# A change to a kernel

A Trainium2 kernel in Tile. Each change is traced through the code before it is run; then its result is given, and at the end why.

## The inputs

From the reference program:

~~~python
D_MODEL = 1024
BATCH = 1
SEQ = 1024
DEPTH = 2
GRID_W = 64
CTX_LEN = 256
N_EVEN = (DEPTH + 1) // 2
N_ODD = DEPTH // 2
NORM_EPS = 1e-6
ROPE_BASE = 10000.0
RET_HEADS = 8
RET_HD = 64
RET_W = RET_HEADS * RET_HD
RET_CHUNK = 128
RWKV_HEADS = 8
RWKV_HD = 64
RWKV_W = RWKV_HEADS * RWKV_HD
DECAY_LORA = 64
A_LORA = 64
RWKV_GN_EPS = 64e-5
HY_W = 512
HY_ORDER = 2
HY_BANDS = 16
HY_EMB = 1 + 2 * HY_BANDS
HY_FFN = 64
HY_SHORT = 3
HY_TARGET = 1e-2
HY_FAST_PCT = 0.3
HY_SLOW_PCT = 1.5
NA_HEADS = 8
NA_HD = 64
NA_W = NA_HEADS * NA_HD
NA_WIN_R = 8
NA_WIN_C = 16
E_RQ = 0
E_RK = RET_W
E_RV = 2 * RET_W
E_RZ = 3 * RET_W
E_WZ = 4 * RET_W
E_SHIFT = E_WZ + RWKV_W
SHIFT_W = 3 * RWKV_W + 2 * DECAY_LORA + 2 * A_LORA
EVEN_IN = E_SHIFT + SHIFT_W
S_K = RWKV_W
S_V = 2 * RWKV_W
S_WD = 3 * RWKV_W
S_AD = S_WD + 2 * DECAY_LORA
O_HZ = 3 * HY_W
O_NQ = 4 * HY_W
O_NK = O_NQ + NA_W
O_NV = O_NK + NA_W
O_NZ = O_NV + NA_W
ODD_IN = O_NZ + NA_W
F32 = jnp.float32
~~~

The reference program's inputs, by name, type and shape:

~~~text
x: float32 [1, 1024, 1024]
c: float32 [1, 1024]
ctx: float32 [1, 256, 1024]
c_ctx: float32 [1024]
ada_w: float32 [2, 1024, 3072]
ada_b: float32 [2, 3072]
norm_w: float32 [2, 1024]
final_norm_w: float32 [1024]
even_w_in: float32 [1, 1024, 4352]
even_w_out: float32 [1, 1024, 1024]
ret_decay: float32 [1, 2, 8]
rw_mu: float32 [1, 1792]
rw_w0: float32 [1, 2, 512]
rw_w2: float32 [1, 2, 64, 512]
rw_a0: float32 [1, 2, 512]
rw_a2: float32 [1, 2, 64, 512]
rw_kk: float32 [1, 512]
rw_ka: float32 [1, 512]
rw_rk: float32 [1, 8, 64]
rw_ln_w: float32 [1, 512]
rw_ln_b: float32 [1, 512]
odd_w_in: float32 [1, 1024, 4096]
odd_w_out: float32 [1, 1024, 1024]
hy_conv_w: float32 [1, 3, 1536]
hy_conv_b: float32 [1, 1536]
hy_w1: float32 [1, 33, 64]
hy_b1: float32 [1, 64]
hy_f1: float32 [1, 64]
hy_w2: float32 [1, 64, 64]
hy_b2: float32 [1, 64]
hy_f2: float32 [1, 64]
hy_w3: float32 [1, 64, 2048]
hy_bias: float32 [1, 2, 512]
na_rpb: float32 [1, 8, 15, 31]
~~~

## The kernel

This version passes the check below. Parts that the changes do not touch are left out, as marked.

~~~python
import math
from contextlib import ExitStack
import numpy as np
import concourse.bass as bass
import concourse.tile as tile
from concourse import mybir
F32 = mybir.dt.float32
F32R = mybir.dt.float32r
I32 = mybir.dt.int32
AF = mybir.ActivationFunctionType
ALU = mybir.AluOpType
AX = mybir.AxisListType
PSUM = bass.MemoryType.PSUM
DRAM = bass.MemoryType.DRAM
P = 128
DM = 1024
SEQ = 1024
CTX = 256
TOK = CTX + SEQ
NTT = TOK // P
# ... lines 21 to 33 left out
NCOL = _o
# ... lines 35 to 42 left out
def host_constants():
# ... lines 44 to 55 left out
    tt = np.arange(SEQ)
# ... lines 57 to 60 left out
    rope = np.concatenate([cos, cos, -sin, sin], 1).reshape(8, P, 128).transpose(1, 0, 2)
    return {"cst": cst, "rope": np.ascontiguousarray(rope, dtype=f), "eyel": eye_lanes(),
            **dft_constants(), **hyena_constants()}
def dft_constants():
# ... lines 65 to 83 left out
    for b in range(2):
        for k in range(8):
            F = np.zeros((2, 8, 2, 8))
            G = np.zeros((2, 8, 2, 8))
# ... lines 88 to 125 left out
    hi, lo = math.log(1e-2) / 0.3, math.log(1e-2) / 1.5
# ... lines 127 to 129 left out
def na_bias_layout(rpb):
# ... lines 131 to 133 left out
    for rb in range(2):
        for cc, (c0, kc0) in enumerate(((0, 0), (16, 8), (48, 32))):
# ... lines 136 to 139 left out
            rs, cs = np.clip(r - 4, 0, 8), np.clip(c - 8, 0, 48)
# ... lines 141 to 144 left out
def host_layout(I):
    z = np.zeros(P, np.asarray(I["c"]).dtype)
    cols = np.concatenate([
# ... lines 148 to 172 left out
class K:
    def __init__(self, tc, ins, stack):
        self.tc, self.nc, self.i, self.stack = tc, tc.nc, ins, stack
        self.dr = stack.enter_context(tc.tile_pool(name="dr", bufs=1, space=DRAM))
        self.cp = stack.enter_context(tc.tile_pool(name="cp", bufs=1, reuse_waits="tile"))
        nc = self.nc
        self.cols = self.cp.tile([P, NCOL], F32, name="cols")
        nc.sync.dma_start(self.cols, ins["cols"])
        self.cst = self.cp.tile([P, NCST], F32, name="cst")
        nc.sync.dma_start(self.cst, ins["cst"])
        self.ident = self.k("ident")
# ... lines 184 to 186 left out
    def k(self, name):
        o, w = KOFF[name]
        return self.cst[:, o:o + w]
# ... lines 190 to 208 left out
        nc.scalar.activation(sc, cc, AF.Tanh, scale=0.5)
# ... lines 210 to 212 left out
    def ada(self, layer, pool, psp, wtag="aw", wbufs=2):
# ... lines 214 to 218 left out
        for blk in range(6):
# ... lines 220 to 225 left out
            if blk < 4:
                nc.vector.tensor_copy(rows, ps[0:2, :])
                pt = psp.tile([P, 4, 2], F32, name="adat", tag="mm")
# ... lines 229 to 234 left out
            else:
                c0 = (blk - 4) * 512
# ... lines 237 to 256 left out
    def modT(self, xns, t0, nhi, nlo, mc, v, pool, psp):
        nc = self.nc
        n = len(xns) * P
        for k in range(8):
# ... lines 261 to 267 left out
            nc.vector.tensor_scalar(tmp[:, :n], ps[:, :n], sc, sh, op0=ALU.mult, op1=ALU.add)
            nc.vector.tensor_tensor(lo, tmp[:, :n], hi.bitcast(F32), op=ALU.subtract)
    def wsplit(self, src, c0s, n, pool, tag="w", bufs=2, lo_eng=None):
        nc = self.nc
        hi = pool.tile([P, 8, n], F32R, name=tag + "hi", tag=tag + "hi", bufs=bufs)
        lo = pool.tile([P, 8, n], F32R, name=tag + "lo", tag=tag + "lo", bufs=bufs)
        w = n // len(c0s)
        for kk in (0, 4):
            raw = pool.tile([P, 4, n], F32, name=tag + "raw", tag=tag + "raw", bufs=2)
            for j, c0 in enumerate(c0s):
                nc.sync.dma_start(raw[:, :, j * w:(j + 1) * w],
                                  src.rearrange("(k p) n -> p k n", p=P)[:, kk:kk + 4, c0:c0 + w])
            nc.scalar.activation(hi[:, kk:kk + 4], raw, AF.Copy)
            (lo_eng or nc.gpsimd).tensor_tensor(lo[:, kk:kk + 4], raw, hi[:, kk:kk + 4].bitcast(F32), op=ALU.subtract)
        return hi, lo
    def mm3(self, ps, lh, ll, rh, rl, nk=8, start=True, stop=True):
        nc = self.nc
        n = 0
        for k in range(nk):
            for a, b in ((lh(k), rh(k)), (lh(k), rl(k)), (ll(k), rh(k))):
                nc.tensor.matmul(ps, a, b, start=start and n == 0, stop=stop and n == 3 * nk - 1)
                n += 1
def phase_a(s, D):
    nc, tc, i = s.nc, s.tc, s.i
    with ExitStack() as st:
        np_ = st.enter_context(tc.tile_pool(name="a_n", bufs=1, reuse_waits="tile"))
        nhi = np_.tile([P, 8, TOK], F32R, name="nhi")
        nlo = np_.tile([P, 8, TOK], F32R, name="nlo")
        psp = st.enter_context(tc.tile_pool(name="a_ps", bufs=4, reuse_waits="tile", space=PSUM))
        with ExitStack() as s0:
            pl = s0.enter_context(tc.tile_pool(name="a_in", bufs=2, reuse_waits="tile"))
# ... lines 299 to 301 left out
            for t0, nt, v in ((0, 2, 1), (2, 4, 0), (6, 4, 0)):
                xns = []
                for t in range(t0, t0 + nt):
                    xt = pl.tile([P, DM], F32, name="xt", tag="xt", bufs=3)
                    src = i["ctx"][t * P:(t + 1) * P, :] if t < 2 else i["x"][(t - 2) * P:(t - 1) * P, :]
                    nc.sync.dma_start(xt, src)
                    ss = pl.tile([P, 1], F32, name="ss", tag="ss", bufs=6)
                    xn = pl.tile([P, DM], F32, name="xn", tag="xn", bufs=5)
                    nc.scalar.activation(xn, xt, AF.Square, accum_out=ss)
                    nc.vector.tensor_scalar(ss, ss, 1.0 / DM, EPS, op0=ALU.mult, op1=ALU.add)
                    r = s.rsqrt(pl, ss, 1, "rs")
# ... lines 313 to 318 stand in the diff
        def chan(hi, lo, sub, evict):
            for b0, bn in NB:
                ps = psp.tile([P, 512], F32, name="mmps", tag="mm")
                w = slice(sub * P, (sub + 1) * P)
                s.mm3(ps[:, :bn], lambda k: hi[:, k, w], lambda k: lo[:, k, w],
                      lambda k: nhi[:, k, b0:b0 + bn], lambda k: nlo[:, k, b0:b0 + bn])
                evict(ps[:, :bn], b0, bn)
        def bsum(src, evict, mat="bones"):
            for b0, bn in NB:
                ps = psp.tile([P, 512], F32, name="bsps", tag="mm")
                nc.tensor.matmul(ps[:, :bn], s.k(mat), src[:, b0:b0 + bn], start=True, stop=True)
                evict(ps[:, :bn], b0, bn)
# ... lines 331 to 334 left out
        nc.vector.tensor_scalar(om, mu, -1.0, 1.0, op0=ALU.mult, op1=ALU.add)
        with ExitStack() as s1:
            wk = s1.enter_context(tc.tile_pool(name="a_wk", bufs=2, reuse_waits="tile"))
            def shift_tile(hi, lo, sub, ch):
                U = wk.tile([P, TOK + 3], F32, name="U", tag="U", bufs=2)
                S = wk.tile([P, TOK], F32, name="S", tag="S", bufs=3)
                for z in (0, CTX + 1, TOK + 2):
                    nc.gpsimd.memset(U[:, z:z + 1], 0.0)
                def evict(ps, b0, bn):
                    nc.scalar.activation(S[:, b0:b0 + bn], ps, AF.Identity, scale=om[:, ch:ch + 1])
                    if b0 == 0:
                        nc.vector.tensor_copy(U[:, 1:CTX + 1], ps[:, :CTX])
                        nc.vector.tensor_copy(U[:, CTX + 2:bn + 2], ps[:, CTX:bn])
                    else:
                        nc.vector.tensor_copy(U[:, b0 + 2:b0 + bn + 2], ps)
                chan(hi, lo, sub, evict)
                T = wk.tile([P, TOK], F32, name="T", tag="T", bufs=2)
                nc.gpsimd.tensor_tensor(T[:, :CTX], U[:, 0:CTX], U[:, 2:CTX + 2], op=ALU.add)
                nc.gpsimd.tensor_tensor(T[:, CTX:], U[:, CTX + 1:TOK + 1], U[:, CTX + 3:TOK + 3], op=ALU.add)
                nc.vector.scalar_tensor_tensor(S, T, hm[:, ch:ch + 1], S, op0=ALU.mult, op1=ALU.add)
                return S
            for u in range(2):
                hi, lo = s.wsplit(W, [2560 + 512 + u * 256], 256, wp)
                for sub in range(2):
                    p = 2 * u + sub
                    S = shift_tile(hi, lo, sub, 4 + p)
                    nc.sync.dma_start(D["kkr"][:, p, 0, :], S)
                    sq = wk.tile([P, TOK], F32, name="sq", tag="T", bufs=2)
                    nc.scalar.activation(sq, S, AF.Square, scale=s.c("kkw", p))
                    rn = wk.tile([P, TOK], F32, name="rn", tag="rn", bufs=2)
                    bsum(sq, lambda ps, b0, bn: nc.vector.tensor_scalar(rn[:, b0:b0 + bn], ps, 1e-24, None,
                                                                        op0=ALU.max))
                    nc.scalar.activation(rn, rn, AF.Sqrt, scale=4.0)
                    nc.vector.reciprocal(rn, rn)
                    nc.vector.scalar_tensor_tensor(rn, S, s.c("kkw", p), rn, op0=ALU.mult, op1=ALU.mult)
                    nc.sync.dma_start(D["kkr"][:, p, 1, :], rn)
            for nm, base, cb in (("r", 2560, 0), ("v", 2560 + 1024, 8)):
                for u in range(2):
                    hi, lo = s.wsplit(W, [base + u * 256], 256, wp)
                    for sub in range(2):
                        S = shift_tile(hi, lo, sub, cb + 2 * u + sub)
                        nc.sync.dma_start(D["v"][:, 2 * u + sub, :] if nm == "v" else D["kkr"][:, 2 * u + sub, 2, :], S)
            hi, lo = s.wsplit(W, [2560 + 1536], 256, wp)
            S = shift_tile(hi, lo, 0, 12)
            nc.scalar.activation(S, S, AF.Tanh)
# ... lines 380 to 436 stand in the diff
        nc, i = s.nc, s.i
        rd = i["ret_decay"]
        lg = pool.tile([P, 2, 8], F32, name="lg")
        nc.sync.dma_start(lg, bass.AP(tensor=rd.tensor, offset=rd.offset, ap=[[0, P], [8, 2], [1, 8]]))
        lgs = pool.tile([P, 8], F32, name="lgs")
        for d in range(2):
            nc.sync.dma_start(lgs[d * 64:(d + 1) * 64], bass.AP(tensor=rd.tensor, offset=rd.offset + 8 * d,
                                                               ap=[[0, 64], [1, 8]]))
        for t in (lg, lgs):
            nc.scalar.activation(t, t, AF.Exp)
            nc.vector.tensor_scalar(t, t, -1.0, None, op0=ALU.mult)
        self.gch = pool.tile([P, 8], F32, name="gch")
        nc.scalar.activation(self.gch, lgs, AF.Exp, scale=128.0)
        self.kdec = pool.tile([P, 8, 2], F32, name="kdec")
        for d in range(2):
            nc.scalar.activation(self.kdec[:, :, d], lg[:, d, :], AF.Exp, scale=s.k("kd")[:, d:d + 1])
        nc.vector.tensor_scalar(self.kdec, self.kdec, 0.125, None, op0=ALU.mult)
        self.eps = pool.tile([P, 1], F32, name="reps")
        nc.vector.memset(self.eps, EPS)
        self.lg, self.lgs = lg, lgs
# ... lines 457 to 464 stand in the diff
            hh = 2 * p + h
            a = wk.tile([P, P], F32, name="da", tag="da", bufs=1)
            nc.scalar.activation(Dm[:, h, :], s.k("dp"), AF.Exp, scale=self.lg[:, 0, hh:hh + 1])
            nc.scalar.activation(a, s.k("dn"), AF.Exp, scale=self.lg[:, 1, hh:hh + 1])
            nc.gpsimd.tensor_tensor(Dm[:, h, :], Dm[:, h, :], s.k("ge"), op=ALU.mult)
            nc.gpsimd.tensor_tensor(a, a, s.k("le"), op=ALU.mult)
            nc.gpsimd.tensor_tensor(Dm[:, h, :], Dm[:, h, :], a, op=ALU.add)
# ... lines 472 to 492 stand in the diff
            if n in bnext:
                nc.vector.tensor_copy(SS[hi, bnext[n]], ps[hi])
        gb = self.gch[:, 2 * p:2 * p + 2, None].to_broadcast([P, 2, 64])
        for k in range(NTT - 1):
            for sl, a, b in ((lo, k, k + 1), (hi, border[k], border[k + 1])):
                t = wk.tile([P, 2, 64], F32, name="st", tag="st", bufs=2)
# ... lines 499 to 507 stand in the diff
                nc.tensor.transpose(qp[:, h, :], qk[:, a:a + 2].rearrange("p a d -> p (a d)"), s.ident)
            qT = wk.tile([P, 3, P], F32, name="qT", tag="qT", bufs=2)
            qD = wk.tile([P, 2, P], F32, name="qD", tag="qD", bufs=2)
            nc.scalar.activation(qT, qp, AF.Copy)
            nc.vector.tensor_tensor(qD, qp[:, 0:2, :], QD, op=ALU.mult)
            sT = wk.tile([P, 2, P], F32, name="sT", tag="sT", bufs=2)
            for h in range(2):
                r = slice(h * 64, h * 64 + 64)
                sp = psp.tile([P, P], F32, name="rsp", tag="mm")
                nc.tensor.matmul(sp, qT[r, 2, :], qT[r, h, :], start=True, stop=True)
                nc.vector.tensor_tensor(sT[:, h, :], sp, Dm[:, h, :], op=ALU.mult)
            yp = psp.tile([P, P], F32, name="ryp", tag="mm")
# ... lines 520 to 539 stand in the diff
def nat_block(d, g):
    return g if d == 0 else (1 - g if g < 2 else 11 - g)
def eye_lanes():
    h, i, t = np.arange(P)[:, None, None] // 32, np.arange(8)[None, :, None], np.arange(32)[None, None, :]
    return np.ascontiguousarray(4 * i + h == t, dtype=np.float32).reshape(P, 256)
class Rwkv:
    C, NS, NG = 64, 2, 10
    def __init__(self, s, D, pl, pb, pc):
        self.s, self.D, self.pl, self.pb, self.pc = s, D, pl, pb, pc
        nc, i, C = s.nc, s.i, self.C
        self.w2 = pl.tile([P, 512], F32, name="w2")
        self.a2 = pl.tile([P, 512], F32, name="a2")
        nc.sync.dma_start(self.w2, i["rw_w2"].rearrange("d l n -> (d l) n"))
        nc.sync.dma_start(self.a2, i["rw_a2"].rearrange("d l n -> (d l) n"))
        self.eye = pl.tile([P, 8, 32], F32, name="eye")
        nc.sync.dma_start(self.eye.rearrange("p a b -> p (a b)"), i["eyel"])
        hc = pl.tile([P, 40], F32, name="hc")
        self.hw0, self.ha0, self.ka2, self.kb = hc[:, 0:8], hc[:, 8:16], hc[:, 16:20], hc[:, 20:24]
        self.lnw, self.lnb, rkh, self.gneps = hc[:, 24:28], hc[:, 28:32], hc[:, 32:36], hc[:, 36:37]
        for dst, src in ((self.hw0, s.c("w0", 0, 8)), (self.ha0, s.c("a0", 0, 8)), (self.ka2, s.c("ka", 0, 4)),
                         (self.lnw, s.c("lnw", 0, 4)), (self.lnb, s.c("lnb", 0, 4)), (rkh, s.c("rk", 0, 4))):
            nc.vector.tensor_scalar(dst, src, 0.5, None, op0=ALU.mult)
        nc.vector.tensor_scalar(self.kb, self.ka2, -1.0, 1.0, op0=ALU.mult, op1=ALU.add)
        nc.vector.memset(self.gneps, GN_EPS)
        self.rkm = pl.tile([P, 4, P], F32, name="rkm")
        for p in range(4):
            nc.vector.tensor_scalar(self.rkm[:, p, :], s.k("bones"), rkh[:, p:p + 1], None, op0=ALU.mult)
        self.scm = pl.tile([P, 256], F32, name="scm")
        nc.vector.memset(self.scm, 1.0)
        nc.vector.memset(self.scm[:, 0:256:C], 0.0)
        self.TT = []
        for j in range(2):
            T = pl.tile([P, 8, C], F32, name=f"TT{j}")
            for r0 in (32, 96):
                nc.gpsimd.memset(T[r0:r0 + 32, :, 0:32], 0.0)
            self.TT.append(T)
    def b1(self, shape, name):
        return self.pb.tile(shape, F32, name=name, tag="b1")
    def stage1(self, hp, g):
        s, D, pl, C, NS = self.s, self.D, self.pl, self.C, self.NS
        nc, b1, ident = s.nc, self.b1, s.ident
        R = dict(ar={}, uv={}, bt={}, gr={}, ga={})
# ... lines 582 to 586 left out
        for d in range(2):
            dr = slice(d * 64, d * 64 + 64)
            t0 = nat_block(d, g) * P
            nc.sync.dma_start(wa[dr], D["wa"][dr, :, t0:t0 + P])
        for d in range(2):
            t0 = nat_block(d, g) * P
            dr = slice(d * 64, d * 64 + 64)
            ca, cr = (0, 64) if d == 0 else (64, 0)
            L = pl.tile([P, 2, 3, P], F32, name="kkr", tag="kkr", bufs=2)
# ... lines 596 to 599 left out
            kt, kkt, rt = (nat(L[:, :, n, :]) for n in range(3))
# ... lines 601 to 610 left out
            th, ta = tw[:, 0], tw[:, 1]
# ... lines 612 to 627 left out
            for q in range(2):
                p = ps0 + q
                nc.scalar.activation(km[:, q, :], ta[:, q, :], AF.Identity, scale=self.ka2[:, p:p + 1],
                                     bias=self.kb[:, p:p + 1])
# ... lines 632 to 664 left out
        t0, t1 = nat_block(0, g) * P, nat_block(1, g) * P
# ... lines 666 to 669 left out
        ps = b1([P, NS, 2, P], "vp")
# ... lines 671 to 680 left out
    def inverse(self, g, R):
        s, D, pl = self.s, self.D, self.pl
# ... lines 683 to 703 left out
        TT = self.TT[g % 2]
# ... lines 705 to 707 left out
    def merge(self, R):
        nc, pl, ident, TT, gu = self.s.nc, self.pl, self.s.ident, R["tt"], R["gu"]
# ... lines 710 to 712 left out
        for nm, rows, dst, cols, op in (
                ("t11p", e, TX, slice(0, 32), lambda d, u: (TT[e[d], u, 0:32], ident[e[d], e[d]])),
                ("xp", o, TX, slice(0, 32), lambda d, u: (gu[d][e[d], u, 32:64], TX[e[d], u, :])),
                ("t21p", e, TT, slice(32, 64), lambda d, u: (TX[o[d], u, :], TT[o[d], u, 32:64]))):
            ps = self.pc.tile([P, 8, 32], F32, name=nm, tag="yp")
# ... lines 718 to 723 left out
    def recur(self, hp, g, R):
        s, D, pl, pc, C, NS = self.s, self.D, self.pl, self.pc, self.C, self.NS
# ... lines 726 to 730 left out
        for t in range(NS):
# ... lines 732 to 743 left out
                nc.tensor.matmul(up[hs[d], q, h, :], R["tt"][hs[d], h * 4 + 2 * q + t, :], RH[hs[d], h, q, :],
                                 start=True, stop=True)
# ... lines 746 to 755 left out
            yp = pc.tile([P, 2, 2, C], F32, name="yp", tag="yp")
# ... lines 757 to 769 left out
    def finish(self, hp, blocks):
        s, D, pl, b1 = self.s, self.D, self.pl, self.b1
# ... lines 772 to 788 left out
        ps = b1([P, 512], "mean")
        nc.tensor.matmul(ps, s.k("bones"), flat(a), start=True, stop=True)
        nc.vector.scalar_tensor_tensor(flat(a), ps, -1.0 / 64, flat(a), op0=ALU.mult, op1=ALU.add)
        sq = bt("fsq")
        nc.scalar.activation(sq, a, AF.Square)
        ps = b1([P, 512], "var")
        nc.tensor.matmul(ps, s.k("bones"), flat(sq), start=True, stop=True)
        rs = bt("frs")
        nc.scalar.activation(flat(rs), ps, AF.Ln, scale=1.0 / 64, bias=self.gneps)
        nc.scalar.activation(rs, rs, AF.Exp, scale=-0.5)
        nc.vector.tensor_tensor(a, a, rs, op=ALU.mult)
        for q in range(2):
            p = 2 * hp + q
            nc.scalar.activation(a[:, :, q, :], a[:, :, q, :], AF.Identity, scale=self.lnw[:, p:p + 1],
                                 bias=self.lnb[:, p:p + 1])
        p0, p1 = both("prod")
        nc.gpsimd.tensor_tensor(p0, p0, p1[:, :, :, ::-1], op=ALU.add)
        v = load("v")
        ps = b1([P, 2, 2, P], "bon")
        for q in range(2):
            nc.tensor.matmul(ps[:, q], self.rkm[:, 2 * hp + q, :], p0[:, :, q, :], start=True, stop=True)
        nc.vector.tensor_tensor(v, v, ps.rearrange("p q b n -> p b q n"), op=ALU.mult)
        nc.gpsimd.tensor_tensor(a, a, v, op=ALU.add)
        z = load("wz")
        nc.vector.tensor_tensor(a, a, z, op=ALU.mult)
        for j, nb in enumerate(blocks):
            nc.sync.dma_start(D["cat"][:, 4 + 2 * hp:6 + 2 * hp, nb * P:nb * P + P], a[:, j])
    def run(self):
        nc = self.s.nc
        todo = []
        for hp in range(2):
            self.S = self.pl.tile([P, 2, 2, self.C], F32, name="S", tag="S", bufs=2)
            nc.vector.memset(self.S, 0.0)
            for g in range(self.NG):
                R = self.stage1(hp, g)
                self.merge(R)
                self.recur(hp, g, R)
                for x in todo:
                    self.finish(*x)
                blocks = [nb for nb in range(self.NG) if max(nb, nat_block(1, nb)) == g]
                todo = [(hp, blocks)] if blocks else []
        for x in todo:
            self.finish(*x)
def phase_b(s, D):
    tc = s.tc
    with ExitStack() as st:
# ... lines 835 to 844 stand in the diff
            s.mc1, s.gate1 = s.ada(1, pf, psf)
def out_proj(s, pl, psp, D, cat, w, gd, ngate, tiles, resid, done, wtag):
    nc, tc = s.nc, s.tc
    gb = pl.tile([P, ngate, DM], F32, name="gb", tag="gb", bufs=1)
    nc.sync.dma_start(gb, bass.AP(tensor=gd.tensor, offset=gd.offset, ap=[[0, P], [DM, ngate], [1, DM]]))
    W = [s.wsplit(w, [c * 256], 256, pl, tag=wtag, bufs=4) for c in range(4)]
    for t, c0, gi in tiles:
        raw = pl.tile([P, 8, P], F32, name="craw", tag="craw", bufs=1)
        nc.sync.dma_start(raw, cat[:, :, c0:c0 + P])
        hi = pl.tile([P, 8, P], F32R, name="chi", tag="chi", bufs=2)
        lo = pl.tile([P, 8, P], F32R, name="clo", tag="clo", bufs=1)
        nc.scalar.activation(hi, raw, AF.Copy)
        nc.vector.tensor_tensor(lo, raw, hi.bitcast(F32), op=ALU.subtract)
        x = pl.tile([P, DM], F32, name="xr", tag="wraw", bufs=2)
        nc.sync.dma_start(x, resid(t))
        h = pl.tile([P, DM], F32, name="hn", tag="hn", bufs=2)
        for c in range(4):
            ps = psp.tile([P, 512], F32, name="ops", tag="mm")
            cs = slice(c * 256, c * 256 + 256)
            s.mm3(ps[:, :256], lambda k: hi[:, k, :], lambda k: lo[:, k, :], lambda k: W[c][0][:, k, :],
                  lambda k: W[c][1][:, k, :])
            nc.vector.tensor_tensor(h[:, cs], ps[:, :256], gb[:, gi, cs], op=ALU.mult)
        nc.gpsimd.tensor_tensor(h, h, x, op=ALU.add)
        done(t, h)
def phase_c(s, D, nhi, nlo, chi, clo):
    nc, tc, i = s.nc, s.tc, s.i
    with ExitStack() as st:
        pl = st.enter_context(tc.tile_pool(name="c", bufs=2, reuse_waits="tile"))
        psp = st.enter_context(tc.tile_pool(name="c_ps", bufs=4, reuse_waits="tile", space=PSUM))
        group = []
        def done(t, h):
# ... lines 876 to 880 left out
            nc.vector.tensor_scalar(ss, ss, 1.0 / DM, EPS, op0=ALU.mult, op1=ALU.add)
            r = s.rsqrt(pl, ss, 1, "rs")
            nc.vector.tensor_scalar(xn, h, r, None, op0=ALU.mult)
            group.append(xn)
            if len(group) == 2:
                if t < 2:
                    s.modT(group, 0, chi, clo, s.mc1, 1, pl, psp)
                else:
                    s.modT(group, (t - 3) * P, nhi, nlo, s.mc1, 0, pl, psp)
                group.clear()
        tiles = [(t, t * P, 1 if t < 2 else 0) for t in range(NTT)]
        out_proj(s, pl, psp, D, D["cat"], i["even_w_out"], s.gate0, 2, tiles,
                 lambda t: i["ctx"][t * P:(t + 1) * P, :] if t < 2 else i["x"][(t - 2) * P:(t - 1) * P, :], done, "w")
def phase_e(s, D):
    nc, tc, i = s.nc, s.tc, s.i
    with ExitStack() as st:
        pl = st.enter_context(tc.tile_pool(name="e", bufs=2, reuse_waits="tile"))
        psp = st.enter_context(tc.tile_pool(name="e_ps", bufs=4, reuse_waits="tile", space=PSUM))
# ... lines 899 to 911 left out
def hyena_kernels(s, D, pl, psp):
# ... lines 913 to 944 left out
    for ct in range(4):
        cs = slice(ct * P, ct * P + P)
# ... lines 947 to 950 left out
        for o in range(2):
            bias = pl.tile([1, P], F32, name="hyb", tag="hyb", bufs=1)
# ... lines 953 to 986 left out
        ps = psp.tile([P, 2, 2, 2, 64], F32, name="d1ps", tag="mm")
# ... lines 988 to 992 left out
def dft_stage2(s, pl, psp, f2, S1, emit):
    nc = s.nc
    flat = S1.rearrange("p k c n -> p (k c n)")
    for q in range(4):
        pt = psp.tile([P, 4, P], F32, name="d2t", tag="mm")
# ... lines 998 to 1000 left out
        rt = pl.tile([P, 4, P], F32, name="d2r", tag="d2r", bufs=2)
        nc.scalar.activation(rt, pt, AF.Copy)
        ps = psp.tile([P, 4, P], F32, name="d2ps", tag="mm")
# ... lines 1004 to 1016 left out
def long_conv(s, D, o, ct, X, pl, psp, fc, emit):
# ... lines 1018 to 1022 left out
    def prod(b, ps, n):
# ... lines 1024 to 1030 left out
        nc.vector.tensor_tensor(p1, ps, KA, op=ALU.mult)
        nc.vector.tensor_tensor(p2, ps, KB, op=ALU.mult)
# ... lines 1033 to 1039 left out
    for q in range(2):
        ps = psp.tile([P, 4, P], F32, name="lo", tag="mm")
        for j in range(4):
            n2 = 4 * q + j
            pt = psp.tile([P, 2, P], F32, name="ltp", tag="mm")
# ... lines 1045 to 1055 left out
class DProj:
    def __init__(self, s, nhi, nlo, psp, wk):
        self.s, self.nhi, self.nlo, self.psp, self.wk = s, nhi, nlo, psp, wk
    def chan(self, hi, lo, sub, evict):
        s, nhi, nlo = self.s, self.nhi, self.nlo
        w = slice(sub * P, (sub + 1) * P)
        for b0 in (0, 512):
            ps = self.psp.tile([P, 512], F32, name="dps", tag="mm")
            s.mm3(ps, lambda k: hi[:, k, w], lambda k: lo[:, k, w],
                  lambda k: nhi[:, k, b0:b0 + 512], lambda k: nlo[:, k, b0:b0 + 512])
            evict(ps, b0, 512)
    def gate_tile(self, hi, lo, sub):
        nc, wk = self.s.nc, self.wk
        G = wk.tile([P, SEQ], F32, name="G1", tag="G1", bufs=2)
        def ev(ps, b0, bn):
            th = wk.tile([P, 512], F32, name="th1", tag="th1", bufs=2)
            nc.scalar.activation(th, ps, AF.Tanh, scale=0.5)
            nc.vector.scalar_tensor_tensor(G[:, b0:b0 + bn], th, 1.0, ps, op0=ALU.add, op1=ALU.mult)
        self.chan(hi, lo, sub, ev)
        return G
def phase_d(s, D, nhi, nlo, chi, clo):
    nc, tc, i = s.nc, s.tc, s.i
    W = i["odd_w_in"]
    with ExitStack() as st:
        psp = st.enter_context(tc.tile_pool(name="d_ps", bufs=4, reuse_waits="tile", space=PSUM))
        wp = st.enter_context(tc.tile_pool(name="d_w", bufs=2, reuse_waits="tile"))
        pj = DProj(s, nhi, nlo, psp, wp)
        for u in range(2):
            for nm, c0 in (("nk", 2560), ("nq", 2048)):
                hi, lo = s.wsplit(W, [c0 + u * 256], 256, wp)
                for sub in range(2):
# ... lines 1087 to 1094 left out
                    def ev(ps, b0, bn):
                        if nm == "nk":
                            nc.scalar.activation(T[:, CTX + b0:CTX + b0 + bn], ps, AF.Copy)
                        else:
                            dst = T[:, b0:b0 + bn].rearrange("p (t r c) -> p r t c", t=4, r=8)
                            nc.scalar.activation(dst, ps.rearrange("p (r t c) -> p r t c", r=8, t=4), AF.Copy,
                                                 scale=0.125)
                    pj.chan(hi, lo, sub, ev)
                    nc.sync.dma_start(D[nm][p], T[:, :TOK if nm == "nk" else SEQ])
        for u in range(2):
            hi, lo = s.wsplit(W, [3072 + u * 256], 256, wp)
            for t in range(NTT):
                ps = psp.tile([P, 512], F32, name="vps", tag="mm")
                h_, l_, tt = (chi, clo, slice(t * P, t * P + P)) if t < 2 else (
# ... lines 1109 to 1118 left out
def phase_h(s, D, nhi, nlo):
    nc, tc, i = s.nc, s.tc, s.i
    W = i["odd_w_in"]
    cvw, cvb = s.c("cvw", 0, 36), s.c("cvb", 0, 12)
    with ExitStack() as st:
        psp = st.enter_context(tc.tile_pool(name="h_ps", bufs=3, reuse_waits="tile", space=PSUM))
        psf = st.enter_context(tc.tile_pool(name="f_ps", bufs=5, reuse_waits="tile", space=PSUM))
        wk = st.enter_context(tc.tile_pool(name="h_wk", bufs=1, reuse_waits="tile"))
        wp = st.enter_context(tc.tile_pool(name="h_w", bufs=2, reuse_waits="tile"))
        pl = st.enter_context(tc.tile_pool(name="h_f", bufs=1, reuse_waits="tile"))
        pj = DProj(s, nhi, nlo, psp, wk)
        fc = fft_constants(s, pl)
        def conv_tile(ch):
# ... lines 1132 to 1136 left out
            def ev(ps, b0, bn):
                nc.scalar.activation(S[:, b0:b0 + bn], ps, AF.Identity, scale=cvw[:, 12 + ch:13 + ch],
                                     bias=cvb[:, ch:ch + 1])
                nc.vector.tensor_copy(U[:, 1 + b0:1 + b0 + bn], ps)
# ... lines 1141 to 1152 left out
        def project(ct):
# ... lines 1154 to 1157 left out
            G = pj.gate_tile(hi, lo, 0)
# ... lines 1159 to 1174 left out
def phase_d2(s, D):
    with ExitStack() as st:
        psn = st.enter_context(s.tc.tile_pool(name="n_ps", bufs=1, reuse_waits="tile", space=PSUM))
        pn = st.enter_context(s.tc.tile_pool(name="n", bufs=1, reuse_waits="tile"))
        neighbourhood(s, D, pn, psn)
def neighbourhood(s, D, pl, ps_):
# ... lines 1181 to 1183 left out
    for p in range(4):
# ... lines 1185 to 1191 left out
        for rg in range(4):
            for cb in range(4):
                src = bass.AP(tensor=nv.tensor, offset=nv.offset + (CTX + rg * 256 + VB[cb]) * 512 + p * P,
# ... lines 1195 to 1199 left out
        for rb in range(2):
            for ct in range(4):
                cc = (0, 1, 1, 2)[ct]
                po = ps_.tile([P, P], F32, name="po", tag="po", bufs=2)
                for h in range(2):
                    hr = slice(h * 64, h * 64 + 64)
                    bi = pl.tile([P, 384], F32, name="bi", tag="bi", bufs=4)
                    nc.sync.dma_start(bi, i["nab"][2 * p + h, rb, cc])
                    sc = ps_.tile([P, 2, 512], F32, name="sc", tag="sc", bufs=2)
                    qt = q[hr, (rb * 4 + ct) * P:(rb * 4 + ct + 1) * P]
                    nc.tensor.matmul(sc[:, 0, :384], qt, kg[hr, rb * 4:rb * 4 + 12, VB[ct]:VB[ct] + 32], start=True,
# ... lines 1211 to 1215 left out
                    nc.vector.tensor_tensor_reduce(E[:, :384], sc[:, 0, :384], bi, op0=ALU.add, op1=ALU.max, scale=1.0,
                                                   scalar=mx[:, 1:2], accum_out=mx[:, 0:1])
                    nc.vector.tensor_scalar(mx[:, 2:3], mx[:, 0:1], -1.0, None, op0=ALU.mult)
                    nc.scalar.activation(E[:, :384], E[:, :384], AF.Exp, bias=mx[:, 2:3], accum_out=mx[:, 3:4])
                    nc.scalar.activation(E[:, 384:], sc[:, 1, :256], AF.Exp, bias=mx[:, 2:3], accum_out=mx[:, 4:5])
                    nc.vector.tensor_scalar(mx[:, 3:4], mx[:, 3:4], mx[:, 4:5], 2.0, op0=ALU.add, op1=ALU.mult)
                    nc.vector.reciprocal(mx[:, 5:6], mx[:, 3:4])
                    nc.vector.tensor_scalar(E, E, mx[:, 5:6], None, op0=ALU.mult)
                    pt = ps_.tile([P, 2, 512], F32, name="pt", tag="pt", bufs=1)
                    for j in range(5):
                        nc.tensor.transpose(pt[:, j // 4, (j % 4) * P:(j % 4 + 1) * P], E[:, j * P:(j + 1) * P], s.ident)
                    PT = pl.tile([P, 5, P], F32, name="PT", tag="PT", bufs=4)
                    nc.scalar.activation(PT[:, 0:4, :], pt[:, 0, :].rearrange("p (a b) -> p a b", a=4), AF.Copy)
                    nc.vector.tensor_copy(PT[:, 4, :], pt[:, 1, 0:P])
                    for j in range(5):
                        v = vw[:, rb + j, ct, hr] if j < 3 else vc[:, j - 3, hr]
                        nc.tensor.matmul(po[hr, :], v, PT[:, j, :], start=j == 0, stop=j == 4)
                zv = z.rearrange("p (r c) -> p r c", c=64)[:, rb * 8:rb * 8 + 8, ct * 16:ct * 16 + 16]
                nc.vector.tensor_tensor(zv, po.rearrange("p (r c) -> p r c", c=16), zv, op=ALU.mult)
        nc.sync.dma_start(D["cat1"][:, 4 + p, :], z)
def hybrid(tc, ins):
    with ExitStack() as st:
        s = K(tc, ins, st)
# ... lines 1239 to 1246 stand in the diff
        phase_b(s, D)
        with ExitStack() as s2:
            np_ = s2.enter_context(tc.tile_pool(name="n1", bufs=1, reuse_waits="tile"))
            nhi = np_.tile([P, 8, SEQ], F32R, name="n1hi")
            nlo = np_.tile([P, 8, SEQ], F32R, name="n1lo")
            with ExitStack() as s3:
                nx = s3.enter_context(tc.tile_pool(name="n1c", bufs=1, reuse_waits="tile"))
                chi = nx.tile([P, 8, CTX], F32R, name="c1hi")
                clo = nx.tile([P, 8, CTX], F32R, name="c1lo")
                phase_c(s, D, nhi, nlo, chi, clo)
                phase_d(s, D, nhi, nlo, chi, clo)
            phase_h(s, D, nhi, nlo)
        phase_d2(s, D)
        phase_e(s, D)
def kernel(**inputs):
# ... lines 1262 to 1265 left out
    ins = {n: nc.dram_tensor(f"in_{n}", a.shape, mybir.dt.from_np(a.dtype), kind="ExternalInput").ap()
# ... lines 1267 to 1273 left out
~~~

## The check

Each version is built for the chip and then run in the instruction-level simulator with its race detector on. The run must end, and the outputs must be finite and agree with the reference within bounds. A version can fail by a data race, a semaphore race, a deadlock, NaN or inf, wrong values, a read of memory that it has not written, or a refusal by the build. The simulator fills memory that was never written with NaN and refuses most reads of bytes that still belong to an earlier tile. Tile gives a tile its slot at its first write; tiles of one tag take their slots in the order in which the code first writes them, while other ready work may be reordered; a deadlock over slots is found when the kernel is built.

## Change 1, to the kernel above

~~~diff
--- before.py
+++ after.py
@@ -313,6 +313,9 @@
                     nc.vector.tensor_scalar(xn, xt, r, None, op0=ALU.mult)
                     xns.append(xn)
                 s.modT(xns, t0 * P, nhi, nlo, mc, v, pl, psp)
+                ts = slice(t0 * P, (t0 + nt) * P)
+                nc.sync.dma_start(D["n"][:, 0, :, ts], nhi[:, :, ts].bitcast(F32))
+                nc.sync.dma_start(D["n"][:, 1, :, ts], nlo[:, :, ts].bitcast(F32))
         wp = st.enter_context(tc.tile_pool(name="a_w", bufs=2, reuse_waits="tile"))
         W = i["even_w_in"]
         NB = ((0, 512), (512, 512), (1024, 256))
@@ -380,57 +383,78 @@
             nc.sync.dma_start(D["wa"][:, 0, :], S)
             S = shift_tile(hi, lo, 1, 13)
             nc.sync.dma_start(D["wa"][:, 1, :], S)
-        with ExitStack() as s2:
-            wk = s2.enter_context(tc.tile_pool(name="a_wr", bufs=2, reuse_waits="tile"))
-            def gate_tile(hi, lo, sub):
-                G = wk.tile([P, TOK], F32, name="G", tag="G", bufs=2)
-                def ev(ps, b0, bn):
-                    th = wk.tile([P, 512], F32, name="th", tag="th", bufs=2)
-                    nc.scalar.activation(th[:, :bn], ps, AF.Tanh, scale=0.5)
-                    nc.vector.scalar_tensor_tensor(G[:, b0:b0 + bn], th[:, :bn], 1.0, ps, op0=ALU.add, op1=ALU.mult)
-                chan(hi, lo, sub, ev)
-                return G
-            def tokmaj(hi, lo, evict):
-                for t in range(NTT):
-                    ps = psp.tile([P, 512], F32, name="tmps", tag="mm")
-                    tt = slice(t * P, (t + 1) * P)
-                    s.mm3(ps[:, :256], lambda k: nhi[:, k, tt], lambda k: nlo[:, k, tt], lambda k: hi[:, k, :],
-                          lambda k: lo[:, k, :])
-                    evict(ps[:, :256].rearrange("p (h d) -> p h d", h=4), t)
-            rope = wk.tile([P, 8, P], F32, name="rope", bufs=1)
-            nc.sync.dma_start(rope, i["rope"])
-            for p in range(4):
-                hi, lo = s.wsplit(W, [p * P, 512 + p * P], 256, wp)
-                def ev(ps, t):
-                    o = wk.tile([P, 4, 64], F32, name="rqk", tag="rqk", bufs=3)
-                    if t < 2:
-                        nc.scalar.activation(o, ps, AF.Copy)
-                    else:
-                        cs, sn = rope[:, t - 2, 0:64], rope[:, t - 2, 64:128]
-                        x = wk.tile([P, 4, 64], F32, name="rx", tag="rx", bufs=2)
-                        b = wk.tile([P, 4, 64], F32, name="rb", tag="rb", bufs=2)
-                        nc.scalar.activation(x, ps, AF.Copy)
-                        nc.vector.tensor_tensor(o, x, cs[:, None, :].to_broadcast([P, 4, 64]), op=ALU.mult)
-                        nc.vector.tensor_tensor(
-                            b.rearrange("p h (b d) -> p h b d", b=2),
-                            x.rearrange("p h (b d) -> p h b d", b=2)[:, :, ::-1, :],
-                            sn.rearrange("p (b d) -> p b d", b=2)[:, None, :, :].to_broadcast([P, 4, 2, 32]),
-                            op=ALU.mult)
-                        nc.gpsimd.tensor_tensor(o, o, b, op=ALU.add)
-                    nc.sync.dma_start(D["rqk"][p, t * P:(t + 1) * P], o)
-                tokmaj(hi, lo, ev)
-            for g in range(2):
-                hi, lo = s.wsplit(W, [1024 + g * 256], 256, wp)
-                def ev(ps, t):
-                    o = wk.tile([P, 4, 64], F32, name="rv", tag="rqk", bufs=3)
-                    nc.scalar.activation(o, ps, AF.Copy)
-                    nc.sync.dma_start(D["rv"][t * P:(t + 1) * P, 4 * g:4 * g + 4], o)
-                tokmaj(hi, lo, ev)
-            for nm, c0 in (("wz", 2048), ("rz", 1536)):
-                for u in range(2):
-                    hi, lo = s.wsplit(W, [c0 + u * 256], 256, wp)
-                    for sub in range(2):
-                        nc.sync.dma_start(D[nm][:, 2 * u + sub, :], gate_tile(hi, lo, sub))
+class Dense:
+    def __init__(self, s, D, pl, psp):
+        self.s, self.D, self.pl, self.psp = s, D, pl, psp
+    def cols(self, c0s, evict):
+        s, D, pl = self.s, self.D, self.pl
+        nc = s.nc
+        W = s.i["even_w_in"]
+        w = 512 // len(c0s)
+        his, los = [], []
+        for k in range(8):
+            raw = pl.tile([P, 512], F32, name="wraw", tag="wraw", bufs=2)
+            for j, c0 in enumerate(c0s):
+                nc.sync.dma_start(raw[:, j * w:(j + 1) * w], W[k * P:(k + 1) * P, c0:c0 + w])
+            hi = pl.tile([P, 512], F32R, name="whi", tag="whi", bufs=8)
+            lo = pl.tile([P, 512], F32R, name="wlo", tag="wlo", bufs=8)
+            nc.scalar.activation(hi, raw, AF.Copy)
+            nc.gpsimd.tensor_tensor(lo, raw, hi.bitcast(F32), op=ALU.subtract)
+            his.append(hi)
+            los.append(lo)
+        for t in range(NTT):
+            n = pl.tile([P, 2, 8, P], F32R, name="nb", tag="nb", bufs=2)
+            nc.sync.dma_start(n.bitcast(F32), D["n"][:, :, :, t * P:(t + 1) * P])
+            ps = self.psp.tile([P, 512], F32, name="dnp", tag="dn")
+            s.mm3(ps, lambda k: n[:, 0, k, :], lambda k: n[:, 1, k, :], lambda k: his[k], lambda k: los[k])
+            evict(ps, t)
+    def qk(self, g):
+        s, D, pl = self.s, self.D, self.pl
+        nc = s.nc
+        def ev(ps, t):
+            o = pl.tile([P, 8, 64], F32, name="rqk", tag="st", bufs=2)
+            ps = ps.rearrange("p (h d) -> p h d", h=8)
+            if t < 2:
+                nc.scalar.activation(o, ps, AF.Copy)
+            else:
+                rope = pl.tile([P, P], F32, name="rope", tag="rope", bufs=2)
+                nc.sync.dma_start(rope, s.i["rope"][:, t - 2, :])
+                cs, sn = rope[:, 0:64], rope[:, 64:128]
+                b = pl.tile([P, 8, 64], F32, name="rb", tag="rb", bufs=1)
+                nc.vector.tensor_tensor(o, ps, cs[:, None, :].to_broadcast([P, 8, 64]), op=ALU.mult)
+                nc.vector.tensor_tensor(
+                    b.rearrange("p h (b d) -> p h b d", b=2),
+                    ps.rearrange("p h (b d) -> p h b d", b=2)[:, :, ::-1, :],
+                    sn.rearrange("p (b d) -> p b d", b=2)[:, None, :, :].to_broadcast([P, 8, 2, 32]), op=ALU.mult)
+                nc.gpsimd.tensor_tensor(o, o, b, op=ALU.add)
+            for j in range(2):
+                nc.sync.dma_start(D["rqkv"][2 * g + j, t * P:(t + 1) * P, 0:4], o[:, 4 * j:4 * j + 4])
+        p = 2 * g
+        self.cols([p * P, 512 + p * P, (p + 1) * P, 512 + (p + 1) * P], ev)
+    def v(self):
+        nc, D, pl = self.s.nc, self.D, self.pl
+        def ev(ps, t):
+            o = pl.tile([P, 512], F32, name="rv", tag="st", bufs=2)
+            nc.scalar.activation(o, ps, AF.Copy)
+            for j in range(4):
+                nc.sync.dma_start(D["rqkv"][j, t * P:(t + 1) * P, 4:6],
+                                  o[:, j * P:(j + 1) * P].rearrange("p (h d) -> p h d", h=2))
+        self.cols([1024], ev)
+    def gate(self, nm, c0):
+        s, D, pl = self.s, self.D, self.pl
+        nc = s.nc
+        def ev(ps, t):
+            th = pl.tile([P, 512], F32, name="th", tag="rb", bufs=1)
+            o = pl.tile([P, 512], F32, name="gt", tag="st", bufs=2)
+            nc.scalar.activation(th, ps, AF.Tanh, scale=0.5)
+            nc.vector.scalar_tensor_tensor(o, th, 1.0, ps, op0=ALU.add, op1=ALU.mult)
+            pt = self.psp.tile([P, 4, P], F32, name="gtp", tag="dn")
+            for j in range(4):
+                nc.tensor.transpose(pt[:, j, :], o[:, j * P:(j + 1) * P], s.ident)
+            o2 = pl.tile([P, 4, P], F32, name="gt2", tag="st", bufs=2)
+            nc.scalar.activation(o2, pt, AF.Copy)
+            nc.sync.dma_start(D[nm][:, :, t * P:(t + 1) * P], o2)
+        self.cols([c0], ev)
 class Retention:
     def __init__(self, s, D, pool, psp):
         self.s, self.D, self.wk, self.psp = s, D, pool, psp
@@ -457,8 +481,6 @@
     def pair(self, p):
         s, D, wk, psp = self.s, self.D, self.wk, self.psp
         nc = s.nc
-        RV = wk.tile([P, NTT, 2, 64], F32, name="RV", tag="RV", bufs=1)
-        nc.sync.dma_start(RV, D["rv"].rearrange("(t p) h d -> p t h d", p=P)[:, :, 2 * p:2 * p + 2, :])
         Dm = wk.tile([P, 2, P], F32, name="Dm", tag="Dm", bufs=1)
         QD = wk.tile([P, 2, P], F32, name="QD", tag="QD", bufs=1)
         for h in range(2):
@@ -472,21 +494,20 @@
             nc.scalar.activation(QD[:, h, :], s.k("qd"), AF.Exp, scale=self.lgs[:, hh:hh + 1])
         nc.scalar.activation(Dm, Dm, AF.Copy, scale=0.125)
         SS = wk.tile([P, NTT, 2, 64], F32, name="SS", tag="SS", bufs=1)
-        Y = wk.tile([P, TOK], F32, name="Y", tag="Y", bufs=1)
         lo, hi = slice(0, 64), slice(64, 128)
         nc.gpsimd.memset(SS[lo, 0], 0.0)
         nc.gpsimd.memset(SS[hi, 1], 0.0)
         border = [1, 0] + list(range(NTT - 1, 1, -1))
         bnext = {a: b for a, b in zip(border[:-1], border[1:])}
         for n in range(NTT):
-            rk = wk.tile([P, 2, 64], F32, name="rk", tag="rk", bufs=2)
-            nc.sync.dma_start(rk, D["rqk"][p, n * P:(n + 1) * P, 2:4])
+            rk = wk.tile([P, 4, 64], F32, name="rk", tag="rk", bufs=2)
+            nc.sync.dma_start(rk, D["rqkv"][p, n * P:(n + 1) * P, 2:6])
             kh = wk.tile([P, 2, 2, 64], F32, name="kh", tag="kh", bufs=2)
-            nc.gpsimd.tensor_tensor(kh, rk[:, :, None, :].to_broadcast([P, 2, 2, 64]),
+            nc.gpsimd.tensor_tensor(kh, rk[:, 0:2, None, :].to_broadcast([P, 2, 2, 64]),
                                     self.kdec[:, 2 * p:2 * p + 2, :, None].to_broadcast([P, 2, 2, 64]), op=ALU.mult)
             ps = psp.tile([P, 2, 64], F32, name="kvps", tag="mm")
             for h in range(2):
-                nc.tensor.matmul(ps[:, h, :], kh[:, h].rearrange("p a d -> p (a d)"), RV[:, n, h, :], start=True,
+                nc.tensor.matmul(ps[:, h, :], kh[:, h].rearrange("p a d -> p (a d)"), rk[:, 2 + h, :], start=True,
                                  stop=True)
             if n < NTT - 1:
                 nc.scalar.activation(SS[lo, n + 1], ps[lo], AF.Copy)
@@ -499,9 +520,9 @@
                 nc.gpsimd.tensor_tensor(t[sl], SS[sl, a], gb[sl], op=ALU.mult)
                 nc.gpsimd.tensor_tensor(SS[sl, b], SS[sl, b], t[sl], op=ALU.add)
         for n in range(NTT):
-            qk = wk.tile([P, 8, 64], F32, name="qk", tag="qk", bufs=2)
-            for a in range(2):
-                nc.sync.dma_start(qk[:, a::2], D["rqk"][p, n * P:(n + 1) * P])
+            qk = wk.tile([P, 12, 64], F32, name="qk", tag="qk", bufs=2)
+            nc.sync.dma_start(qk[:, 0::2], D["rqkv"][p, n * P:(n + 1) * P])
+            nc.sync.dma_start(qk[:, 1:8:2], D["rqkv"][p, n * P:(n + 1) * P, 0:4])
             qp = psp.tile([P, 3, P], F32, name="qp", tag="mm")
             for h in range(3):
                 a = (0, 2, 5)[h]
@@ -520,20 +541,27 @@
             for h in range(2):
                 r = slice(h * 64, h * 64 + 64)
                 nc.tensor.matmul(yp[r, :], SS[:, n, h, :], qD[:, h, :], start=True, stop=False)
-                nc.tensor.matmul(yp[r, :], RV[:, n, h, :], sT[:, h, :], start=False, stop=True)
-            nc.scalar.activation(Y[:, n * P:(n + 1) * P], yp, AF.Copy)
-        rn = wk.tile([P, TOK], F32, name="rn2", tag="rn2", bufs=1)
-        G = wk.tile([P, TOK], F32, name="rG", tag="rG", bufs=1)
-        nc.sync.dma_start(G, D["rz"][:, p, :])
+                nc.tensor.matmul(yp[r, :], qk[:, 8 + 2 * h, :], sT[:, h, :], start=False, stop=True)
+            if n % 4 == 0:
+                Y = wk.tile([P, 512], F32, name="Y", tag="Y", bufs=2)
+            nc.scalar.activation(Y[:, n % 4 * P:(n % 4 + 1) * P], yp, AF.Copy)
+            if n % 4 == 3 or n == NTT - 1:
+                self.norm(p, Y, n // 4 * 512, (n % 4 + 1) * P)
+    def norm(self, p, Y, c0, w):
+        s, D, wk = self.s, self.D, self.wk
+        nc = s.nc
+        rn = wk.tile([P, 512], F32, name="rn2", tag="rn2", bufs=1)
+        G = wk.tile([P, 512], F32, name="rG", tag="rG", bufs=1)
+        rn, G, Y = rn[:, :w], G[:, :w], Y[:, :w]
+        nc.sync.dma_start(G, D["rz"][:, p, c0:c0 + w])
         nc.scalar.activation(rn, Y, AF.Square)
-        for b0, bn in ((0, 512), (512, 512), (1024, 256)):
-            ps = psp.tile([P, 512], F32, name="rbs", tag="mm")
-            nc.tensor.matmul(ps[:, :bn], s.k("bones"), rn[:, b0:b0 + bn], start=True, stop=True)
-            nc.scalar.activation(rn[:, b0:b0 + bn], ps[:, :bn], AF.Ln, scale=1.0 / 64, bias=self.eps)
+        ps = self.psp.tile([P, 512], F32, name="rbs", tag="mm")
+        nc.tensor.matmul(ps[:, :w], s.k("bones"), rn, start=True, stop=True)
+        nc.scalar.activation(rn, ps[:, :w], AF.Ln, scale=1.0 / 64, bias=self.eps)
         nc.scalar.activation(rn, rn, AF.Exp, scale=-0.5)
         nc.vector.scalar_tensor_tensor(rn, rn, 0.5, Y, op0=ALU.mult, op1=ALU.mult)
         nc.gpsimd.tensor_tensor(rn, rn, G, op=ALU.mult)
-        nc.sync.dma_start(D["cat"][:, p, :], rn)
+        nc.sync.dma_start(D["cat"][:, p, c0:c0 + w], rn)
     def run(self):
         for p in range(4):
             self.pair(p)
@@ -835,10 +863,19 @@
         pl = st.enter_context(tc.tile_pool(name="b", bufs=1, reuse_waits="tile"))
         pb = st.enter_context(tc.tile_pool(name="b_ps", bufs=2, reuse_waits="tile", space=PSUM))
         pc = st.enter_context(tc.tile_pool(name="b_pc", bufs=1, reuse_waits="tile", space=PSUM))
-        psf = st.enter_context(tc.tile_pool(name="b_pf", bufs=2, reuse_waits="tile", space=PSUM))
+        psf = st.enter_context(tc.tile_pool(name="b_pf", bufs=1, reuse_waits="tile", space=PSUM))
+        psd = st.enter_context(tc.tile_pool(name="b_pd", bufs=1, reuse_waits="tile", space=PSUM))
         Rwkv(s, D, pl, pb, pc).run()
-        with tc.tile_pool(name="br", bufs=1, reuse_waits="tile") as pf:
-            Retention(s, D, pf, psf).run()
+        with tc.tile_pool(name="bd", bufs=1, reuse_waits="tile") as pd, tc.tile_pool(name="br", bufs=1, reuse_waits="tile") as pf:
+            dn, rt = Dense(s, D, pd, psd), Retention(s, D, pf, psf)
+            dn.gate("wz", 2048)
+            dn.qk(0)
+            dn.v()
+            dn.gate("rz", 1536)
+            rt.pair(0)
+            dn.qk(1)
+            for p in range(1, 4):
+                rt.pair(p)
         with tc.tile_pool(name="bh", bufs=1, reuse_waits="tile") as pf:
             hyena_kernels(s, D, pf, psf)
         with tc.tile_pool(name="ba", bufs=1, reuse_waits="tile") as pf:
@@ -1239,8 +1276,8 @@
         nc = s.nc
         D = {n: s.dram(n, sh) for n, sh in (
             ("kkr", [P, 4, 3, TOK]), ("v", [P, 4, TOK]), ("wz", [P, 4, TOK]), ("wa", [P, 2, TOK]),
-            ("rqk", [4, TOK, 4, 64]), ("rv", [TOK, 8, 64]), ("rz", [P, 4, TOK]),
-            ("cat", [P, 8, TOK]), ("y", [2, 2, 10, P, 2, P]), ("prod", [2, 2, 10, P, 2, P]),
+            ("rqkv", [4, TOK, 6, 64]), ("rz", [P, 4, TOK]),
+            ("n", [P, 2, 8, TOK]), ("cat", [P, 8, TOK]), ("y", [2, 2, 10, P, 2, P]), ("prod", [2, 2, 10, P, 2, P]),
             ("la", [2, 2, 8, 2, 32, 32]), ("lt", [2, 2, 8, 2, 32, 32]), ("h1", [SEQ, DM]), ("spec", [2, 4, P, 16, P]), ("nq", [4, P, SEQ]), ("nk", [4, P, TOK]),
             ("nv", [TOK, 512]), ("nz", [4, P, SEQ]), ("cat1", [P, 8, SEQ]))}
         phase_a(s, D)
~~~

### Trace

1. The hunks, in order.
- `phase_a`: two DMAs copy `nhi`, `nlo` to the new `D["n"]`, [P, 2, 8, TOK].
- The `a_wr` block is removed. Class `Dense` is added: SBUF tags `wraw`, `whi`, `wlo`, `nb`, `st`, `rope`, `rb`, PSUM tag `dn`; it writes `D["rqkv"]`, `D["wz"]`, `D["rz"]`.
- `pair`: `RV` and the full-width `Y` go; `rk` grows to 4 slots, `qk` to 12, both read `D["rqkv"]`.
- `norm` runs per 512 columns, `Y` has `bufs=2`.
- `phase_b`: `b_pf` drops from 2 buffers to 1, `b_pd` is new with 1; the `Dense` calls stand after `Rwkv(s, D, pl, pb, pc).run()`.
- `D`: `rqk` and `rv` become `rqkv` [4, TOK, 6, 64]; `n` is added.

2. `D["n"]`. The trips (0,2), (2,4), (6,4) give `ts` = 0:256, 256:768, 768:1280, all of TOK = 1280, each after `s.modT`. Both sides are fp32 through `.bitcast(F32)`, so the sync queue is asked for no cast. `cols` reads columns `t * P:(t + 1) * P`: 0:128 first, 1152:1280 last, all written in `phase_a`.

3. Is `nb` a legal matmul operand? The tile is `F32R`, is filled by `nc.sync.dma_start(n.bitcast(F32), ...)` and is fed to `mm3` as `n[:, 0, k, :]`. The Trainium skill, "DMA: Bandwidth & Descriptors", states that a float32r destination always casts and that casting is for the GpSimd queue only; the bitcast makes this destination fp32 and avoids that rule. Whether the build accepts a float32r operand whose writer is an fp32 DMA, the Trainium skill does not say. The point stays open.

4. Slots in `cols`. `whi` and `wlo` have `bufs=8` and k = 0..7 fills all eight. The next call's k = 0 waits for the `mm3` of t = 9, which needs nothing from the next call. `wraw` alternates two slots, each freed by its copy and subtract. `ps` is [P, 512] fp32, 2048 bytes, one bank, with `start` on the first of 24 matmuls.

5. `gate` on the single `dn` slot. Per trip: `ps` is written, read by the Tanh and by `scalar_tensor_tensor` into `o`, then released. `pt` (4 × 128 × 4 = 2048 bytes) takes the slot and reads only `o`. On tag `st`, `o` takes one slot and `o2` the other; the next `o` waits for the transposes, the next `o2` for the DMA. Can `ps` of t+1 seize `dn` ahead of `pt`? Tiles of one tag are first written in code order, so `pt` comes first. No cycle forms. `scalar_tensor_tensor(o, th, 1.0, ps, ...)` has one PSUM tensor input, which is the permitted number. `o2[c, j, tok]` lands in `D[nm][:, j, tok]`, channel `c0 + j*128 + c`, as the old `2 * u + sub` layout had it.

6. `qk(g)` and `v`. With g = 0, `c0s` = 0, 512, 128, 640 and `w` = 128: `o` slots 0:4 hold q,q,k,k of pair 0, slots 4:8 those of pair 1. With g = 1: 256, 768, 384, 896 for pairs 2 and 3. `v` writes columns 1024 + j·128 to `rqkv[j, :, 4:6]`, heads 2j and 2j+1. The rope multiplies read `ps` on VectorE, one PSUM input each; GpSimd adds `o` and `b`, both in SBUF.

7. Order for retention. `pair(0)` follows `qk(0)`, `v()` and `gate("rz")`. `pair(1)` needs `qk(0)`; `pair(2)` and `pair(3)` follow `qk(1)`. Every read of `rqkv` and `rz` has an earlier writer in the code.

8. Indices in `pair`. `rk` = `rqkv[..., 2:6]` = k0, k1, v0, v1; `rk[:, 0:2]` is k and `rk[:, 2 + h]` is v. `qk[:, 0::2]` puts q0, q1, k0, k1, v0, v1 at 0, 2, 4, 6, 8, 10; `qk[:, 1:8:2]` puts q0, q1, k0, k1 at 1, 3, 5, 7. `a` = 0, 2, 5 reads slots 0:2, 2:4, 5:7 = (q0,q0), (q1,q1), (k0,k1). `8 + 2 * h` = 8, 10. Slots 9 and 11 are never written and never read.

9. `mm` on one slot. `qp` is released after `qT` and `qD`; each `sp` after its multiply into `sT`; `yp` needs `qD` and `sT`, both complete by then. `norm` fires at n = 3 (c0 0, w 512), n = 7 (512, 512), n = 9 (1024, 256); `rbs` follows the copy out of `yp`. Retention never holds two `mm` tiles together. `hyena_kernels` and `ada` also use `psf`. In `ada`, `tensor_copy(rows, ps[0:2, :])` precedes `pt`, which would free `ps`; whether either function holds two `mm` tiles at once is decided in lines left out. The bank total is unchanged: 2 before, 1 + 1 now. The SBUF total cannot be formed, since pool `b` is mostly left out; `bd` adds about 59 KiB per partition while `br` shrinks.

10. `D["wz"]`: who writes it before its first read? Before the change the removed loop `for nm, c0 in (("wz", 2048), ("rz", 1536))` wrote it in `phase_a`. The only writer now is `dn.gate("wz", 2048)`. The reader is `z = load("wz")` in `Rwkv.finish`, reached from `run`. `run` is plain Python: for hp = 0, `blocks` is first non-empty at g = 1 (nb = 0: max(0, 1) = 1; nb = 1: max(1, 0) = 1), so `finish(0, [0, 1])` is traced at g = 2. All `finish` calls, including the closing `for x in todo`, are traced before `run()` returns. In `phase_b`, `Rwkv(s, D, pl, pb, pc).run()` stands above `dn.gate("wz", 2048)`. The body of `load` is left out; its argument names the DRAM tile, as `load("v")` does for `D["v"]`.

11. What follows from that order. Tile derives dependencies from the access history in trace order. At each `load("wz")` no write to `D["wz"]` has been traced, so the load waits on no write of `D["wz"]`. The later stores in `gate` are writes after those reads, so they are ordered behind them, not ahead. The accesses are therefore ordered and do not race, but in the wrong direction: on every schedule the load at hp = 0, g = 2 fetches bytes of `D["wz"]` that no instruction has written. Those bytes hold the NaN fill. If the reads were let through, `tensor_tensor(a, a, z, op=ALU.mult)` would turn `a` into NaN, and the DMA would carry it to `D["cat"][:, 4:6]`, and for hp = 1 to `6:8`. `out_proj` contracts over all 8 chunks of `cat`, so NaN would then reach every token of `h` and the output.

12. Weighing. The certain fault is the read of `D["wz"]` before any write; it is met early in the RWKV loop and depends on no schedule. Three build-time questions would come earlier if real: the float32r operand of step 3, `psf` at one buffer under unseen code, and SBUF space. The printed lines prove none of them. The first event in the fault is the read of never-written memory and NaN is its consequence; if the load itself is let through, the failure would show as NaN instead. The forecast is failure at that read of unwritten DRAM.

Verdict before the run: it reads memory that it has not written, or goes out of bounds (chance of passing: 4 in 100).

### Result

The version produced NaN or inf.

~~~text
NonfiniteError: wz_66 has 32768 nan elements, 100%
~~~

## Trying a fix

Steps 10 and 11 found this fault. The tile wz_66 is loaded in finish; 32768 is 128 × 2 × 128, one block of D["wz"], and 100% NaN means wholly unwritten. dn.gate("wz", 2048) must be traced before Rwkv's run.

~~~diff
--- before.py
+++ after.py
@@ -866,8 +866,8 @@
         psf = st.enter_context(tc.tile_pool(name="b_pf", bufs=1, reuse_waits="tile", space=PSUM))
         psd = st.enter_context(tc.tile_pool(name="b_pd", bufs=1, reuse_waits="tile", space=PSUM))
-        Rwkv(s, D, pl, pb, pc).run()
         with tc.tile_pool(name="bd", bufs=1, reuse_waits="tile") as pd, tc.tile_pool(name="br", bufs=1, reuse_waits="tile") as pf:
             dn, rt = Dense(s, D, pd, psd), Retention(s, D, pf, psf)
             dn.gate("wz", 2048)
+            Rwkv(s, D, pl, pb, pc).run()
             dn.qk(0)
             dn.v()
~~~

Every load of wz now follows ten stores covering all 1280 columns. Pools bd and br already stood open beside b, so the peak should not grow, and the bank count stays the same. Opening bd and br before the tiles of b are created changes the trace order, which is the main build risk. The NaN stop may also have hidden a wrong value in retention, though the printed indices agree. Chance of passing: 84 in 100.

The patched version passed the check.

The run confirms that tracing `dn.gate("wz", 2048)` ahead of `run()` cures the fault. It was not run on a chip. All of the `Dense` class stays, and the other dense calls are still traced after `Rwkv`. Reading 32768 as "one block of D["wz"]" was a guess, since the body of `load` is left out. The new trace order and the retention indices passed too, though no run tested those hunks alone.

## Why change 1 failed

The deciding rule comes from the order of the code: outside run-time loops, Tile's access history makes a read wait for a write to the same bytes only if that write is traced before it. A write traced later is ordered behind the read and cannot supply its bytes.

What protected the load before the change was the phase order: the loop `for nm, c0 in (("wz", 2048), ("rz", 1536))` stood in `phase_a`, and all of `phase_b` was traced after it.

A chip would be harmed too: `tensor_tensor(a, a, z, op=ALU.mult)` would multiply by whatever those DRAM bytes held (not run).

The trace in hindsight. Steps 10 and 11 decided it, and the order they found holds. The verdict missed the kind of failure: the run reported NaN. Step 12 had named the NaN result as the alternative.

Step 10 rested on the left-out body of `load`, and the name in the message supports its reading. Steps 9 and 12 left open the slots of `b_pf` in `ada` and `hyena_kernels`, the SBUF space and the float32r operand `nb`. The failing version was built and ran, so none of them caused a refusal. The patched version keeps `nb` and the one buffer of `b_pf` and passes; that pass settles nothing about `nb` on the chip.

To carry over. When a change moves the code that fills a DRAM tile to a later place in the trace, find every reader of that tile by name, including those in untouched methods, and confirm that the bytes each one reads have a writer traced before it.
